# A change to a kernel

A Trainium2 kernel in raw Bass. Each change is traced through the code before it is run; then its result is given, and at the end why.

## The inputs

From the reference program:

~~~python
D_MODEL = 1024
BATCH = 1
SEQ = 1024
DEPTH = 1
DEC_BATCH = 8
DEC_SEQ = 8
PAST_LEN = 1024
PAGE_SIZE = 128
D_CONV = D_MODEL // 2
CONV_WIDTH = 3
N_HEADS = 8
HEAD_DIM = 64
D_ATT = N_HEADS * HEAD_DIM
D_FF = 4 * D_MODEL
Q_BLOCK = 128
RMS_EPS = 1e-6
SB_BIAS_INIT = -8.0
SPLIT_POINTS = (D_CONV, 2 * D_CONV, 3 * D_CONV,
                3 * D_CONV + D_ATT, 3 * D_CONV + 2 * D_ATT, 3 * D_CONV + 3 * D_ATT,
                3 * D_CONV + 3 * D_ATT + D_MODEL)
D_IN = 3 * D_CONV + 3 * D_ATT + 2 * D_MODEL
kernel_name = "hybrid_shortconv_stickbreaking_step"
_drawn_inputs = setup_inputs
def setup_inputs(seed: int = 0) -> dict:
    key = jax.random.key(seed)
    ks = jax.random.split(key, 20)
    n_pages = PAST_LEN // PAGE_SIZE
    n_used = DEC_BATCH * n_pages
    n_pool = n_used + n_used // 4
    f32 = jnp.float32
    x_prompt = jax.random.normal(ks[0], (BATCH, SEQ, D_MODEL), f32)
    x_sample = jax.random.normal(ks[1], (DEC_BATCH, DEC_SEQ, D_MODEL), f32)
    cache_k = jax.random.normal(ks[2], (DEPTH, n_pool, PAGE_SIZE, N_HEADS, HEAD_DIM), f32)
    cache_v = jax.random.normal(ks[3], (DEPTH, n_pool, PAGE_SIZE, N_HEADS, HEAD_DIM), f32)
    state_conv = jax.random.normal(ks[4], (DEPTH, DEC_BATCH, CONV_WIDTH - 1, D_CONV), f32)
    page_table = jax.random.permutation(ks[5], n_pool)[:n_used].astype(jnp.int32).reshape(DEC_BATCH, n_pages)
    norm1_w = 1.0 + 0.02 * jax.random.normal(ks[6], (DEPTH, D_MODEL), f32)
    w_in = jax.random.normal(ks[7], (DEPTH, D_MODEL, D_IN), f32) * D_MODEL ** -0.5
    conv_w = jax.random.normal(ks[8], (DEPTH, CONV_WIDTH, D_CONV), f32) * CONV_WIDTH ** -0.5
    w_proj_conv = jax.random.normal(ks[9], (DEPTH, D_CONV, D_MODEL), f32) * D_CONV ** -0.5
    w_proj_attn = jax.random.normal(ks[10], (DEPTH, D_ATT, D_MODEL), f32) * D_ATT ** -0.5
    att_bias = SB_BIAS_INIT + 0.1 * jax.random.normal(ks[16], (DEPTH, N_HEADS), f32)
    w_out = jax.random.normal(ks[11], (DEPTH, D_MODEL, D_MODEL), f32) * D_MODEL ** -0.5
    norm2_w = 1.0 + 0.02 * jax.random.normal(ks[12], (DEPTH, D_MODEL), f32)
    w_up = jax.random.normal(ks[13], (DEPTH, D_MODEL, D_FF), f32) * D_MODEL ** -0.5
    w_down = jax.random.normal(ks[14], (DEPTH, D_FF, D_MODEL), f32) * D_FF ** -0.5
    norm_f_w = 1.0 + 0.02 * jax.random.normal(ks[15], (D_MODEL,), f32)
    return {"x_prompt": x_prompt, "x_sample": x_sample, "cache_k": cache_k, "cache_v": cache_v,
            "state_conv": state_conv, "page_table": page_table, "norm1_w": norm1_w, "w_in": w_in,
            "conv_w": conv_w, "w_proj_conv": w_proj_conv, "w_proj_attn": w_proj_attn,
            "att_bias": att_bias, "w_out": w_out,
            "norm2_w": norm2_w, "w_up": w_up, "w_down": w_down, "norm_f_w": norm_f_w}
def setup_inputs(seed=0):
    import zlib
    import numpy as np
    out = dict(_drawn_inputs(seed))
    spreads = {}
    factors = {'cache_k': 5.94,
     'cache_v': 4.694,
     'w_proj_attn': 4.687,
     'att_bias': 8.0,
     'norm2_w': 3.39,
     'norm_f_w': 2.846}
    for name, (base, spread) in spreads.items():
        noise = np.random.default_rng([zlib.crc32(name.encode()), seed]).standard_normal(out[name].shape)
        drawn = base * np.exp(spread * noise) if base else spread * noise
        out[name] = __import__('jax').numpy.asarray(drawn.astype(out[name].dtype))
    for name, factor in factors.items():
        out[name] = (out[name] * factor).astype(out[name].dtype)
    return out
~~~

## The kernel

This version passes the check below. Parts that the changes do not touch are left out, as marked.

~~~python
from contextlib import ExitStack
import concourse.bass as bass
from concourse import mybir
F32 = mybir.dt.float32
F32R = mybir.dt.float32r
I32 = mybir.dt.int32
ALU = mybir.AluOpType
ACT = mybir.ActivationFunctionType
P = 128
EPS = 1e-6
Z_MAX = 40.0
MASKED = -1e30
Q, K, V, C, U, B = range(6)
GRAN = 4
N_CONST = 2
N_COLS_IN = 6
N_EARLY, N_STEPS = 5, 79
CONV_STEPS = 7
def ds(start, size):
    return bass.ds(start, size)
def hybrid_layer(nc, x_prompt, x_sample, cache_k, cache_v, state_conv, page_table, norm1_w, w_in, conv_w,
                 w_proj_conv, w_proj_attn, att_bias, w_out, norm2_w, w_up, w_down, norm_f_w,
                 y_prompt, y_sample, k_prompt, v_prompt, conv_prompt, k_sample, v_sample, conv_sample):
    _, SEQ, D = x_prompt.shape
    NSEQ, NEW, _ = x_sample.shape
    _, N_POOL, PAGE, NH, HD = cache_k.shape
    N_PAGES = page_table.shape[1]
    DC = state_conv.shape[3]
    D_FF = w_up.shape[2]
    SMP = NSEQ * NEW
    NTOK = SEQ + SMP
    KT = D // P
    NB = SEQ // P
    NPAIR = NH * HD // P
    PAST = N_PAGES * PAGE
    KEYS = PAST + SMP
    NQ = D_FF // D
    NITER = NSEQ // 2
    assert PAGE == P and 2 * HD == P and DC == NPAIR * P and NB == 8 and PAST == 8 * P and 2 * NEW * NSEQ == P
    CH = [(0, 364), (364, 728), (728, NTOK)]
    COL = {Q: 3 * DC, K: 3 * DC + D // 2, V: 3 * DC + D, C: DC, U: 2 * DC, B: 0}
    COL_GC, COL_GA = 3 * DC + 3 * NH * HD, 3 * DC + 3 * NH * HD + D
# ... lines 43 to 53 left out
    def rows(w):
        return w.rearrange("o (k p) n -> p (o k) n", p=P)
    win, wpc, wpa, wo, wup, wdn = map(rows, (w_in, w_proj_conv, w_proj_attn, w_out, w_up, w_down))
    ctx = ExitStack()
    with ctx:
        cursor = [(nc.sbuf_base + 31) // 32 * 32]
        def place(name, shape, dt, at=None):
            size = 4
            for n in shape[1:]:
                size *= n
            off = cursor[0] if at is None else at
            if at is None:
                cursor[0] += (size + 31) // 32 * 32
            return nc.alloc_sbuf_tensor_at(name, shape, dt, offset=off)
        ident = place("ident", [P, P], F32)
        identr = place("identr", [P, P], F32R)
        ones = place("ones", [P, P], F32)
        diag_cap = place("diag_cap", [P, P], F32)
        new_cap = place("new_cap", [P, NITER * SMP], F32)
        bias_p = place("bias_p", [P, NH], F32)
        bias_s = place("bias_s", [P, 1], F32)
        N_OLD = 2 * NSEQ
        N_END = 2 + 2 * NSEQ
        AT_CW = NPAIR * N_OLD
        AT_W2 = AT_CW + 3 * NPAIR
        N_COL = AT_W2 + KT
# ... lines 80 to 88 left out
        WIDE = KT * NTOK
# ... lines 90 to 104 left out
        CW = 364
# ... lines 106 to 108 left out
        CWB = -(-4 * CW // 32) * 32
        XIN = r4 + 4 * NTOK + CWB
# ... lines 111 to 115 left out
        NY = 3
# ... lines 117 to 121 left out
        ks = place("ks", [P, NPAIR * SMP], F32)
        vs = place("vs", [SMP, NPAIR * P], F32)
# ... lines 124 to 127 left out
        NV = 2 + SEQ + NSEQ * (2 + NEW)
        vcu = place("vcu", [P, NV], F32)
        NZ, NT = 4, 2
# ... lines 131 to 134 left out
        stage = [place(f"stage{s}", [P, GRAN * P], F32) for s in range(2)]
        otmp = place("otmp", [P, 2 * P], F32)
        ends = place("ends", [P, NPAIR * N_END], F32)
        assert cursor[0] <= nc.sbuf_usable_end, cursor[0] - nc.sbuf_usable_end
        cursor[0] = scratch
        cache = [place(f"cache{s}", [P, GRAN * NPAIR * P], F32) for s in range(4)]
        ROWS = NPAIR * 2 * NEW
        NWIN = 2 * NPAIR
        WIN = P + 2 * NEW
        qblk = place("qblk", [P, NWIN * WIN], F32)
        kct = [place(f"kct{s}", [P, NPAIR * 512], F32) for s in range(2)]
        zs_c = place("zs_c", [P, KEYS], F32)
        sp_s = place("sp_s", [P, KEYS], F32)
        swT = place("swT", [P, (N_PAGES + 1) * P], F32)
        so = [place(f"so{s}", [ROWS, NPAIR * P], F32) for s in range(2)]
        end_rows = place("end_rows", [NPAIR * N_END, P], F32)
        assert cursor[0] <= nc.sbuf_usable_end, cursor[0] - nc.sbuf_usable_end
        cursor[0] = r2
        xr = place("xr", [P, (NB + 1) * D], F32)
        sq0 = place("sq0", [P, D], F32)
        w1b = place("w1b", [P, D], F32)
        def f32(t):
            return t.bitcast(F32)
        def blocks(t, n=P):
            return t.rearrange("p (k n) -> p k n", n=n)
        ps = ctx.enter_context(nc.psum_tensor("ps", [P, 8 * 512], F32))
        X_BANK = [2 + 2 * (b % 3) for b in range(NB + 1)]
        def bank(b, a=0, e=512):
            return ps[:, b * 512 + a:b * 512 + e]
        ZB, TURN, AVB = 3, 5, 7
        credits = []
        def sem(name, credit=0):
            s = ctx.enter_context(nc.semaphore(name))
            if credit:
                credits.append((s, credit))
            return s
        consts_in = sem("consts_in")
        const_step = sem("const_step")
        w1_in, bias_in = sem("w1_in"), sem("bias_in")
# ... lines 174 to 198 left out
        ends_made, ends_turned, end_rows_made, ends_out = (sem(n) for n in ("ends_made", "ends_turned", "end_rows_made", "ends_out"))
        page_in = [sem(f"page_in{s}") for s in range(4)]
        page_used = sem("page_used", 4)
        qblk_zero, qblk_made = sem("qblk_zero"), sem("qblk_made")
        s_turned = sem("s_turned")
# ... lines 204 to 206 left out
        s_zc = sem("s_zc", 1)
        s_exp, s_sp, s_suffix, s_arg, s_w = (sem(n) for n in ("s_exp", "s_sp", "s_suffix", "s_arg", "s_w"))
        swt_made = sem("swt_made")
        so_full, so_copied, so_made = sem("so_full"), sem("so_copied"), sem("so_made", 2)
        b_hi, b_lo = sem("b_hi"), sem("b_lo")
# ... lines 212 to 227 left out
        UNITS = 2 * NB
        UNIT = [(h, t) for top in range(NB - 1, 0, -2) for h in range(2) for t in (top, top - 1)]
        def width(u):
            return (UNIT[u][1] + 1) * P
        def groups(u):
            n = width(u) // P
            return [(a, min(a + GRAN, n)) for a in range(0, n, GRAN)]
        def has(u):
            return 0 <= u < UNITS
        def is_pair_end(u):
            return has(u) and u % 2 == 1
# ... lines 239 to 259 left out
        FIRST, LAST = 2, UNITS + 3
        TAIL = UNITS - 1
        N_LATE = 8
        AHEAD = 0.95
        def work(n):
            return 4 * P + sum(width(u) for u in (n + 1, n - 1, n - 2, n - 3) if has(u))
        def nothing():
            pass
# ... lines 268 to 272 left out
            def dense_step():
                order.append(("dense", i, *next(dense)))
# ... lines 275 to 309 left out
        TURNS = [e for e in order if e[0] in ("k_out", "v_out", "turn")]
        turn_no = {e: n for n, e in enumerate(TURNS)}
        W_TURNS = [e for e in order if e[0] == "turn"]
        w_no = {e: n for n, e in enumerate(W_TURNS)}
        AVS = [e for e in order if e[0] == "av"]
        av_no = {e: n for n, e in enumerate(AVS)}
        assert UNITS % NZ == 0
        def both_turned(u, j):
            return av_no[("av", u[0], u[1] | 1, j)]
        N_DENSE = 18
        P1_DENSE = NPAIR * N_DENSE
        def chunk_read(eng, i, k, c):
            if k in (V, C):
                eng.wait_ge(dense_copied, i * 6 + 3 * (k - V) + c + 1)
            else:
                eng.wait_ge(dense_free, i * 12 + 3 * (k if k < V else k - 2) + c + 1 + 3)
        def bank_free(eng, i, k, c):
            if k == Q:
                eng.wait_ge(dense_free, i * 12 + c + 1)
            else:
                chunk_read(eng, i, k - 1, c)
        S_TURNS = 4 * GRAN + 3 + 2
        K_TURNS = 4 * GRAN
        BY_DVE = [t < 4 or t % 2 == 1 for t in range(4 * GRAN)]
        DVE_PAGES = sum(BY_DVE)
        ACT_PAGES = 4 * GRAN - DVE_PAGES
        def kct_copied(eng, j, t):
            if BY_DVE[t]:
                eng.wait_ge(kct_dve, j * DVE_PAGES + sum(BY_DVE[:t + 1]) + 2)
            else:
                eng.wait_ge(kct_act, j * ACT_PAGES + t + 1 - sum(BY_DVE[:t + 1]) + 2)
        def key_use(j):
            return 0 if isinstance(j, int) and j == 0 else j * 2 - 1
        def value_use(j, last):
            return 2 * NITER - 1 if last else j * 2 + 2
        def newest_keys(j, last):
            return j if last else j + 1
        def out_use(j):
            return 0 if isinstance(j, int) and j == 0 else j - 1
        def turns_before(j):
            return 0 if isinstance(j, int) and j == 0 else S_TURNS - K_TURNS
        def s_weights_turned(j, last):
            return j * S_TURNS + (K_TURNS if last else 2 * K_TURNS)
# ... lines 353 to 365 left out
        def apart(eng):
            eng.sem_inc(passed, 1)
        def p1a_done(eng):
            eng.wait_ge(o_made, NPAIR * NB)
            eng.wait_ge(dense_free, 12 * NPAIR + 3)
            eng.wait_ge(turned_used, len(AVS))
            for s in range(2):
                eng.wait_ge(stage_out[s], 48 * NPAIR + 1)
        block = ctx.enter_context(nc.Block())
        @block.sync
        def _(sp_):
            def weight_tile(slot, views, wait):
                sp_.wait_ge(w_split, wait)
                apart(sp_)
                dst = blocks(raw[slot])
                for half, view in enumerate(views):
                    sp_.dma_start(dst[:, half * 4:half * 4 + 4, :], view).then_inc(raw_in[slot], 16)
            def halves(w, k0, col):
                return [w[:, k0 + 4 * s:k0 + 4 * s + 4, ds(col, P)] for s in range(2)]
            sp_.dma_start(w1b[:, :], norm1_w.to_broadcast([P, D])).then_inc(w1_in, 16)
            for b in range(0, NB, 2):
                sp_.dma_start(blocks(xr, D)[:, b:b + 2, :], xp[:, b:b + 2, :]).then_inc(x_in[b // 2], 16)
            sp_.dma_start(xr[0:SMP, NB * D:(NB + 1) * D], xs).then_inc(x_in[NB // 2], 16)
            def store_rows(i, tile, j):
                s = (3 * (tile == V) + j) % 2
                sp_.wait_ge(stage_made, i * 6 + 3 * (tile == V) + j + 1)
                apart(sp_)
                prompt, sample = kv_out[tile]
                if j < 2:
                    sp_.dma_start(prompt[:, j * GRAN:(j + 1) * GRAN, ds(i * P, P)], blocks(stage[s])).then_inc(stage_out[s], 16)
                else:
                    sp_.dma_start(sample[:, ds(i * P, P)], stage[s][0:SMP, 0:P]).then_inc(stage_out[s], 16)
            def win_tile(n):
                if n < 6 * NPAIR:
                    i, k = n // 6, n % 6
                    weight_tile(k % 2, halves(win, 0, i * P + COL[k]), n + 1)
# ... lines 402 to 407 left out
                    store_rows(e[1], K, e[2])
                if e[0] == "v_out":
                    store_rows(e[1], V, e[2])
            with nc.allow_non_contiguous_dma(reason="small constants"):
                for n in range(P // NEW):
                    sp_.dma_start(bias_s[n * NEW:(n + 1) * NEW, :],
                                  att_bias[:, n % NH:n % NH + 1].to_broadcast([NEW, 1])).then_inc(bias_in, 16)
            sp_.wait_ge(consts_in, 16 * N_CONST)
            sp_.wait_ge(z_full, NPAIR * UNITS)
            def page_groups(j, src, use, first=False):
                for g in range(4):
                    if first and g == 2:
                        p1a_done(sp_)
                    sp_.wait_ge(page_used, use * 4 + g + 1)
                    apart(sp_)
                    numbers = [sp_.value_load(pages[0:1, ds(j * (2 * N_PAGES) + g * GRAN + n, 1)]) for n in range(GRAN)]
                    for n, page in enumerate(numbers):
                        sp_.dma_start(cache[g][:, n * NPAIR * P:(n + 1) * NPAIR * P].rearrange("p (o n) -> p o n", o=1),
                                      src[ds(page, 1), :, :].rearrange("o p n -> p o n")).then_inc(page_in[g], 16)
            page_groups(0, ck, 0, True)
            with sp_.Fori(0, NITER - 1) as j:
# ... lines 429 to 468 left out
            for s in range(2):
                sp_.wait_ge(stage_out[s], 16 * 3 * NPAIR + 1)
            sp_.wait_ge(ends_out, 16 * 2 * NPAIR)
        @block.gpsimd
        def _(pool):
# ... lines 474 to 476 left out
            steps = [0]
            def step(ins):
                steps[0] += 1
                ins.then_inc(const_step, 1)
                pool.wait_ge(const_step, steps[0])
# ... lines 482 to 489 left out
            def split(t2, s, used):
                pool.wait_ge(raw_in[s], t2 * 32 + 32)
                if used is not None:
                    pool.wait_ge(*used)
                apart(pool)
                g.tensor_copy(wh[s][:, :], raw[s][:, :]).then_inc(w_hi, 1)
                return s
            def split_lo(s, t):
                pool.wait_ge(w_hi, t + 1)
                apart(pool)
                g.tensor_tensor(wl[s][:, :], raw[s][:, :], f32(wh[s][:, :]), ALU.subtract).then_inc(w_split, 1)
            for t in range(2):
                split(0, t, None)
                split_lo(t, t)
            for n in range(P // NEW):
                cap = ones[:, 0:NEW] if n == 0 else ones[:, NEW:2 * NEW]
                step(g.memset(cap, 0.0))
                step(g.affine_select(out=cap, in_=cap, compare_op=ALU.is_gt, fill=1.0, base=-NEW * n,
                                     pattern=[[-1, NEW]], channel_multiplier=1))
                step(g.affine_select(out=cap, in_=cap, compare_op=ALU.is_ge, fill=1.0, base=NEW - 1 + NEW * n,
                                     pattern=[[0, NEW]], channel_multiplier=-1))
                if n:
                    step(g.tensor_tensor(ones[:, 0:NEW], ones[:, 0:NEW], cap, ALU.mult))
            step(g.tensor_scalar(ones[:, 0:NEW], ones[:, 0:NEW], MASKED, Z_MAX, ALU.mult, ALU.add))
            step(g.memset(new_cap[:, :], MASKED))
            for j in range(NITER):
                for n in range(2):
                    at = j * SMP + (2 * j + n) * NEW
                    step(g.tensor_copy(new_cap[n * ROWS:(n + 1) * ROWS, at:at + NEW], ones[n * ROWS:(n + 1) * ROWS, 0:NEW]))
            step(g.memset(ones[:, :], 1.0))
            with g.Fori(1, 3 * NPAIR) as j:
                for s in range(2):
                    split(j, s, (dense_done, j * 6 + 3 * s - 6 + 3))
                    split_lo(s, j * 2 + s)
            T0 = 3 * NPAIR
# ... lines 525 to 527 left out
            def p2_tile(j, n, used):
                split(j * 3 + (T0 + n // 2), n % 2, used)
                split_lo(n % 2, j * 6 + (2 * T0 + n))
            def p2_rest(j):
                p2_tile(j, 2, (gate_done, j * 12 + 3))
                p2_tile(j, 3, (gate_done, j * 12 + 6))
                p2_tile(j, 4, (proj_done, j * 6 + 3))
                p2_tile(j, 5, (gate_done, j * 12 + 9))
# ... lines 536 to 550 left out
        def _(pe):
            mm, tr = nc.tensor.matmul, nc.tensor.transpose
            def product(out, w, lo_w, ks, mov_h, mov_l, cols, first=True, last=True):
                n = len(ks)
                for a, k in enumerate(ks):
                    x = slice(k * NTOK + cols[0], k * NTOK + cols[1])
                    for m, (lhs, rhs) in enumerate(((w, mov_h), (w, mov_l), (lo_w, mov_h))):
                        ins = mm(out, lhs[:, k * P:(k + 1) * P], rhs[:, x], start=(first and a == 0 and m == 0),
                                 stop=(last and a == n - 1 and m == 2))
                return ins
            def width_of(c):
                return CH[c][1] - CH[c][0]
# ... lines 563 to 576 left out
            def turn_bank(e):
                n = turn_no[e]
                if n >= 2:
                    was = TURNS[n - 2]
                    if was[0] == "turn":
                        pe.wait_ge(tl_made, w_no[was] + 1)
                    else:
                        pe.wait_ge(stage_made, was[1] * 6 + 3 * (was[0] == "v_out") + was[2] + 1)
                return TURN + n % 2
# ... lines 586 to 658 left out
            def keys(j):
                for g in range(4):
                    n, half = g // 2, g % 2
                    pe.wait_ge(page_in[g], key_use(j) * 64 + 64)
                    for a in range(GRAN):
# ... lines 664 to 666 left out
                        else:
                            pe.wait_ge(so_made, out_use(j) * 2 + t + 1)
                        b = TURN + t % 2
                        for p in range(NPAIR):
                            ins = tr(bank(b, p * P, (p + 1) * P), cache[g][:, (a * NPAIR + p) * P:(a * NPAIR + p + 1) * P], ident[:, :])
                        ins.then_inc(s_turned, 1)
                        if g and a % 2:
                            logits(j, g - 1, a // 2)
                pe.wait_ge(new_z_read, j + 1)
                apart(pe)
                for w in range(NWIN):
                    if w == NWIN - 1:
                        logits(j, 3, 0)
                        logits(j, 3, 1)
                    p = w % NPAIR
                    ins = mm(bank(AVB, 0, SMP), qblk[:, w * P:(w + 1) * P], ks[:, p * SMP:(p + 1) * SMP],
                             start=(w == 0), stop=(w == NWIN - 1))
                ins.then_inc(new_z_full, 1)
            def logits(j, g, part):
                n, half = g // 2, g % 2
                if part == 0:
                    for engine in (True, False):
                        pages_of = [t for t in range(g * GRAN, (g + 1) * GRAN) if BY_DVE[t] == engine]
                        if pages_of:
                            kct_copied(pe, j, pages_of[-1])
                    if g == 0:
                        pe.wait_ge(s_zc, j + 1)
                        pe.wait_ge(qblk_made, j * 4 + 4)
                for p in range(2 * part, 2 * part + 2):
                    w = n * NPAIR + p
                    ins = mm(bank(ZB + half), qblk[:, w * P:(w + 1) * P], kct[g % 2][:, p * 512:(p + 1) * 512],
                             start=(w == 0), stop=(w == NWIN - 1))
                if part:
                    ins.then_inc(page_used, 1)
            def values(j, last):
                def turn_weights(t):
                    if t < 2:
                        kct_copied(pe, newest_keys(j, last), 4 * GRAN - 2 + t)
                    else:
                        pe.wait_ge(swt_made, j * 3 + 1)
                    apart(pe)
                    for b in range(GRAN * t, min(GRAN * (t + 1), N_PAGES + 1)):
                        m = P if b < N_PAGES else SMP
                        ins = tr(ps[0:m, (TURN + t % 2) * 512 + (b % GRAN) * P:(TURN + t % 2) * 512 + (b % GRAN) * P + P],
                                 zs_c[:, b * P:b * P + m], ident[:, :])
                    ins.then_inc(s_turned, 1)
                def page_sums(n, half):
                    g = 2 * n + half
                    if n == 0:
                        pe.wait_ge(swt_made, j * 3 + half + 1)
                    pe.wait_ge(page_in[g], value_use(j, last) * 64 + 64)
                    for a in range(GRAN):
                        at = (half * GRAN + a) * P + n * ROWS
                        ins = mm(ps[0:ROWS, n * 512:(n + 1) * 512], swT[:, at:at + ROWS],
                                 cache[g][:, a * NPAIR * P:(a + 1) * NPAIR * P], start=(half == 0 and a == 0), stop=False)
                    ins.then_inc(page_used, 1)
                def new_sum(n):
                    if n == 0:
                        pe.wait_ge(swt_made, j * 3 + 3)
                        apart(pe)
                    at = N_PAGES * P + n * ROWS
                    mm(ps[0:ROWS, n * 512:(n + 1) * 512], swT[0:SMP, at:at + ROWS], vs[:, :], start=False, stop=True).then_inc(so_full, 1)
                def turn_outputs(n):
                    pe.wait_ge(so_copied, j * 2 + n + 1)
                    apart(pe)
                    for p in range(NPAIR):
                        ins = tr(bank(TURN + n, p * ROWS, (p + 1) * ROWS), so[n][:, p * P:(p + 1) * P], ident[0:ROWS, 0:ROWS])
                    ins.then_inc(s_turned, 1)
                pe.wait_ge(s_w, j + 1)
                apart(pe)
                turn_weights(0)
                turn_weights(1)
                page_sums(0, 0)
                turn_weights(2)
                page_sums(0, 1)
                new_sum(0)
                page_sums(1, 0)
                turn_outputs(0)
                page_sums(1, 1)
                new_sum(1)
                turn_outputs(1)
            p1a_done(pe)
            pe.wait_ge(ends_made, 2 * NPAIR)
            tr(ps[0:NPAIR * N_END, 2 * 512:2 * 512 + P], ends[:, :], ident[:, :]).then_inc(ends_turned, 1)
            pe.wait_ge(ks_made, NPAIR)
            pe.wait_ge(v_made, 3 * NPAIR)
# ... lines 753 to 759 left out
            with pe.Fori(0, KT // 2) as j:
                for h in range(2):
                    for k in range(2):
                        n = 3 * h + k
                        pe.wait_ge(w_split, j * 6 + base + n + 1)
                        for c in range(3):
                            d = 6 * h + 3 * k + c
# ... lines 767 to 779 left out
            def plain_tile(slot, tile_no, first_step, mov_h, mov_l, ready=None):
                pe.wait_ge(w_split, tile_no)
                for c in range(3):
                    pe.wait_ge(step_free, first_step + c + 1)
                    if ready is not None:
                        pe.wait_ge(ready[0], ready[1] + c)
                    product(bank(3 * slot + c, 0, width_of(c)), wh[slot], wl[slot], range(KT), mov_h, mov_l, CH[c]).then_inc(step_done, 1)
            with pe.Fori(0, KT // 2) as j:
                for h in range(2):
                    def turn_x(g):
                        n = 3 * h + g
                        pe.wait_ge(xt_free, j * 6 + n + 1)
                        apart(pe)
                        for b in range(GRAN * g, min(GRAN * g + GRAN, NB + 1)):
                            m = P if b < NB else SMP
                            ins = tr(bank(6 + n % 2, (b % GRAN) * P, (b % GRAN) * P + m), xin[0:m, b * P:(b + 1) * P], ident[0:m, 0:m])
                        ins.then_inc(xt_turned, 1)
# ... lines 797 to 837 left out
        def _(act):
            A = nc.scalar.activation
# ... lines 840 to 847 left out
            def root(b):
                n, r = (P if b < NB else SMP), stat[b]
                act.wait_ge(x_in[b // 2], 16)
                if b == 0:
                    act.wait_ge(const_step, N_EARLY)
                else:
                    act.wait_ge(x_squared, b)
                A(sq0[0:n, :], xr[0:n, b * D:(b + 1) * D], ACT.Square, accum_out=r[0:n, 0:1]).then_inc(x_squared, 1)
                act.wait_ge(x_squared, b + 1)
                A(r[0:n, 1:2], r[0:n, 0:1], ACT.Sqrt, scale=1.0 / D, bias=eps[0:n, 0:1]).then_inc(x_root, 1)
# ... lines 858 to 887 left out
            for e in order:
# ... lines 889 to 913 left out
                elif e[0] == "turn":
# ... lines 915 to 921 left out
                    A(blocks(th[n % NT], 2 * P)[:, 0:z - a, x:x + P], blocks(bank(TURN + turn_no[e] % 2, 0, (z - a) * P)),
                      ACT.Copy).then_inc(th_made, 1)
                elif e[0] == "out":
                    _, i, u = e
# ... lines 926 to 929 left out
                    r, o = slice(h * HD, h * HD + HD), slice(HD - h * HD, 2 * HD - h * HD)
                    A(otmp[r, :], ps[o, AVB * 512:AVB * 512 + 2 * P], ACT.Copy).then_inc(otmp_made, 1)
            def keys(j, between=()):
                copy_keys(act, j, between, False, kct_act, lambda out, in_: A(out, in_, ACT.Copy))
            def softplus(j):
                act.wait_ge(s_zc, j + 1 + 1)
                A(sp_s[:, :], zs_c[:, :], ACT.Exp).then_inc(s_exp, 1)
                act.wait_ge(s_exp, j + 1)
                A(sp_s[:, :], sp_s[:, :], ACT.Ln, bias=1.0).then_inc(s_sp, 1)
            def weights(j):
                act.wait_ge(s_arg, j + 1)
                A(zs_c[:, :], zs_c[:, :], ACT.Exp).then_inc(s_w, 1)
            def values(j, last):
                for t in range(3):
                    n = P if t < 2 else SMP
                    w = 512 if t < 2 else P
                    act.wait_ge(s_turned, s_weights_turned(j, last) + t + 1)
                    A(swT[0:n, t * 512:t * 512 + w], ps[0:n, (TURN + t % 2) * 512:(TURN + t % 2) * 512 + w], ACT.Copy).then_inc(swt_made, 1)
                for n in range(2):
                    act.wait_ge(so_full, j * 2 + n + 1)
                    A(so[n][:, :], ps[0:ROWS, n * 512:(n + 1) * 512], ACT.Copy).then_inc(so_copied, 1)
            p1a_done(act)
            act.wait_ge(ends_turned, 1)
            A(end_rows[:, :], ps[0:NPAIR * N_END, 2 * 512:2 * 512 + P], ACT.Copy).then_inc(end_rows_made, 1)
            act.wait_ge(end_rows_made, 1)
            for i in range(NPAIR):
                new, own = AT_CW + i * 2, i * N_OLD
                act.dma_start(cp[:, i * P:(i + 1) * P], end_rows[new:new + 2, :]).then_inc(ends_out, 16)
                act.dma_start(cs[:, i * P:(i + 1) * P], end_rows[own:own + N_OLD, :]).then_inc(ends_out, 16)
            keys(0)
            with act.Fori(0, NITER - 1) as j:
                keys(j + 1, ((4, softplus), (7, weights)))
                values(j, False)
            softplus(NITER - 1)
            weights(NITER - 1)
            values(NITER - 1, True)
            act.wait_ge(so_made, 2 * NITER + 2)
            for k in range(KT):
                A(bh[:, k * NTOK:(k + 1) * NTOK], br[:, k * NTOK:(k + 1) * NTOK], ACT.Copy).then_inc(b_hi, 1)
            act.wait_ge(ends_out, 16 * 2 * NPAIR)
            with act.Fori(0, KT // 2) as j:
                for h in range(2):
                    for k in range(2):
                        for c in range(3):
                            d = 6 * h + 3 * k + c
                            act.wait_ge(gate_done, j * 12 + d + 1)
# ... lines 976 to 978 left out
            for c in range(3):
                (a, z) = CH[c]
                act.wait_ge(m_made, 3 * KT - 3 + c + 1 + 3)
                for k in (slice(0, KT // 2), slice(KT // 2, KT)):
                    A(blocks(mh, NTOK)[:, k, a:z], blocks(mg, NTOK)[:, k, a:z], ACT.Copy).then_inc(m_hi, 1)
            act.wait_ge(m_lo, 6)
            with act.Fori(0, KT // 2) as j:
                for h in range(2):
                    f = j * 2 + h
                    for g in range(3):
# ... lines 989 to 991 left out
                        apart(act)
                        A(x1[:, ds(f * NTOK + g * 512, w)], bank(6 + n % 2, 0, w), ACT.Copy).then_inc(xt_free, 1)
                    for c in range(3):
                        n, (a, z) = 3 * h + c, CH[c]
                        act.wait_ge(step_free, j * 6 + n + 1 + 6)
                        apart(act)
                        A(yh[:, ds(f * NTOK + a, z - a)], x1[:, ds(f * NTOK + a, z - a)], ACT.Copy, scale=w2c[:, ds(f, 1)]).then_inc(y_hi, 1)
                        act.wait_ge(ssq_made, j * 6 + n + 1)
                        apart(act)
# ... lines 1001 to 1027 left out
        def _(v):
            V_ = nc.vector
            v.wait_ge(const_step, N_EARLY)
            V_.tensor_copy(identr[:, :], ident[:, :]).then_inc(identr_made, 1)
            def scale_rows(b):
                n, r = (P if b < NB else SMP), stat[b]
                v.wait_ge(x_root, b + 1)
                V_.reciprocal(r[0:n, 2:3], r[0:n, 1:2]).then_inc(x_rec, 1)
                v.wait_ge(x_rec, b + 1)
                V_.scalar_tensor_tensor(out=xr[0:n, b * D:(b + 1) * D], in0=xr[0:n, b * D:(b + 1) * D], scalar=r[0:n, 2:3],
                                        in1=w1b[0:n, :], op0=ALU.mult, op1=ALU.mult).then_inc(x_scaled, 1)
# ... lines 1039 to 1049 left out
            SB = 2 + SEQ
# ... lines 1051 to 1108 left out
            for e in order:
# ... lines 1110 to 1125 left out
                elif e[0] == "suffix":
                    u = e[2]
                    W = width(u)
# ... lines 1129 to 1142 left out
                elif e[0] == "v_out":
# ... lines 1144 to 1146 left out
                    if e[2] < 2:
                        src = stage[s][:, :].rearrange("p (b h d) -> p b h d", h=2, d=HD)
                        dst = vhl[:, e[2] * GRAN * 2 * P:(e[2] + 1) * GRAN * 2 * P].rearrange("p (b h x d) -> p b h x d", h=2, x=2, d=HD)
                        for h in range(2):
                            V_.tensor_copy(dst[:, :, h, h, :], src[:, :, h, :]).then_inc(vh_made, 1)
                        v.wait_ge(vh_made, i * 4 + 2 * e[2] + 2)
                        V_.tensor_tensor(dst[:, :, 0, 1, :], src[:, :, 0, :], f32(dst[:, :, 0, 0, :]), ALU.subtract)
                        V_.tensor_tensor(dst[:, :, 1, 0, :], src[:, :, 1, :], f32(dst[:, :, 1, 1, :]), ALU.subtract).then_inc(v_made, 1)
                    else:
                        V_.tensor_copy(vs[:, ds(i * P, P)], stage[s][0:SMP, 0:P]).then_inc(v_made, 1)
                elif e[0] == "out":
                    u = e[2]
# ... lines 1159 to 1161 left out
                    V_.tensor_tensor(br[r, ds(i * NTOK + (4 * NTOK + t // 2 * (2 * P)), 2 * P)], ps[r, AVB * 512:AVB * 512 + 2 * P],
                                     otmp[r, :], ALU.add).then_inc(o_made, 1)
            evac(NPAIR - 1, N_DENSE - 1)
            def own_q(j):
                for n in range(2):
                    for h in range(2):
                        r = slice(h * HD, h * HD + HD)
                        dst = qblk[r, n * NPAIR * WIN:(n + 1) * NPAIR * WIN].rearrange("p (w x) -> p w x", x=WIN)[:, :, h * NEW:h * NEW + NEW]
                        src = qs[r, :].rearrange("p (w x) -> p w x", x=SMP)[:, :, ds(j * (2 * NEW) + n * NEW, NEW)]
                        V_.tensor_copy(dst, src).then_inc(qblk_made, 1)
            def capped(j):
                v.wait_ge(new_z_full, j + 1)
                V_.scalar_tensor_tensor(out=zs_c[:, PAST:KEYS], in0=bank(AVB, 0, SMP), scalar=bias_s[:, 0:1],
                                        in1=new_cap[:, ds(j * SMP, SMP)], op0=ALU.add, op1=ALU.min).then_inc(new_z_read, 1)
                V_.tensor_scalar(zs_c[:, 0:PAST], ps[:, ZB * 512:ZB * 512 + PAST], bias_s[:, 0:1], Z_MAX,
                                 ALU.add, ALU.min).then_inc(s_zc, 1)
            def keys(j, between=()):
                copy_keys(v, j, between, True, kct_dve, lambda out, in_: V_.tensor_copy(out, in_))
            def suffix(j):
                rev = sp_s[:, :][:, ::-1]
                v.wait_ge(s_sp, j + 1)
                V_.tensor_tensor_scan(rev, rev, rev, 0.0, ALU.add, ALU.bypass).then_inc(s_suffix, 1)
                v.wait_ge(s_suffix, j + 1)
                V_.tensor_tensor(zs_c[:, :], zs_c[:, :], sp_s[:, :], ALU.subtract).then_inc(s_arg, 1)
            def values(j, last):
                for n in range(2):
                    v.wait_ge(s_turned, s_weights_turned(j, last) + 3 + n + 1)
                    for h in range(2):
                        r = slice(h * HD, h * HD + HD)
                        step_ = ROWS + 2 * NEW
                        src = ps[r, (TURN + n) * 512:(TURN + n) * 512 + NPAIR * step_].rearrange("p (w x) -> p w x", x=step_)[:, :, h * NEW:h * NEW + NEW]
                        dst = blocks(br[r, :], NTOK)[:, NPAIR:2 * NPAIR, ds(j * (2 * NEW) + (SEQ + n * NEW), NEW)]
                        ins = V_.tensor_copy(dst, src)
                    ins.then_inc(so_made, 1)
            p1a_done(v)
            v.wait_ge(bias_in, 16 * (P // NEW))
            v.wait_ge(const_step, N_STEPS)
            V_.memset(qblk[:, :], 0.0).then_inc(qblk_zero, 1)
            v.wait_ge(qblk_zero, 1)
            v.wait_ge(qs_made, NPAIR)
# ... lines 1202 to 1216 left out
            with v.Fori(0, KT // 2) as j:
                for h in range(2):
                    for c in range(3):
# ... lines 1220 to 1223 left out
                        v.wait_ge(gate_free, j * 12 + 6 * h + c + 3 + 1 + 2)
                        V_.tensor_tensor(m, bank(2 + 2 * (d % 2), 0, w), sgc[:, a:z], ALU.mult).then_inc(gated_c, 1)
                        V_.tensor_tensor(sga[:, a:z], bank(3 + 2 * (d % 2), 0, w), sga[:, a:z], ALU.mult).then_inc(gated_a, 1)
                        v.wait_ge(gated_c, j * 6 + d + 1)
# ... lines 1228 to 1260 left out
                    def low(n):
                        a, z = CH[n % 3]
                        y = ds((j * 2 + n // 3) * NTOK + a, z - a)
                        v.wait_ge(h_hi, g * (3 * KT) + j * 6 + n + 1)
                        V_.tensor_tensor(hl[:, y], ts_[n % 2][:, 0:z - a], f32(hh[:, y]), ALU.subtract).then_inc(h_lo, 1)
# ... lines 1266 to 1289 left out
INPUTS = ["x_prompt", "x_sample", "cache_k", "cache_v", "state_conv", "page_table", "norm1_w", "w_in", "conv_w",
          "w_proj_conv", "w_proj_attn", "att_bias", "w_out", "norm2_w", "w_up", "w_down", "norm_f_w"]
def kernel(**inputs):
# ... lines 1293 to 1303 left out
    for name in INPUTS:
        a = np.ascontiguousarray(inputs[name])
        arrays["in_" + name] = a
        args.append(nc.dram_tensor("in_" + name, a.shape, mybir.dt.from_np(a.dtype), kind="ExternalInput").ap())
    for name, shape in shapes:
        args.append(nc.dram_tensor("out_" + name, shape, F32, kind="ExternalOutput").ap())
# ... lines 1310 to 1313 left out
~~~

## The check

Each version is built for the chip and then run in the instruction-level simulator with its race detector on. The run must end, and the outputs must be finite and agree with the reference within bounds. A version can fail by a data race, a semaphore race, a deadlock, NaN or inf, wrong values, a read of memory that it has not written, or a refusal by the build. The simulator fills memory that was never written with NaN and refuses most reads of bytes that still belong to an earlier tile. The race detector takes semaphore waits and drains, with what follows from them, as order. Queue order serves between TensorE's matmuls and transposes, except in the row-tile case below; on another engine it does not order a compute instruction's write after an earlier compute instruction's read, whatever the distance. It also counts as data races, when nothing orders them, two engines on one PSUM bank and 32-partition quadrant, reads included; two matmuls from different row tiles of one tiling mode into one bank and quadrant; and two Pool instructions in which different Q7 cores both read or both write the same 16 partitions, the cores being counted from each operand's start partition. A wait on an engine's compute instruction covers its earlier compute instructions. Most reads of SBUF or PSUM bytes last written under another tensor's name are refused, padding included.

## Change 1, to the kernel above

~~~diff
--- before.py
+++ after.py
@@ -14,7 +14,7 @@
 GRAN = 4
 N_CONST = 2
 N_COLS_IN = 6
-N_EARLY, N_STEPS = 5, 79
+N_EARLY, N_STEPS = 5, 78
 CONV_STEPS = 7
 def ds(start, size):
     return bass.ds(start, size)
@@ -138,15 +138,13 @@
         assert cursor[0] <= nc.sbuf_usable_end, cursor[0] - nc.sbuf_usable_end
         cursor[0] = scratch
         cache = [place(f"cache{s}", [P, GRAN * NPAIR * P], F32) for s in range(4)]
-        ROWS = NPAIR * 2 * NEW
-        NWIN = 2 * NPAIR
-        WIN = P + 2 * NEW
-        qblk = place("qblk", [P, NWIN * WIN], F32)
+        TILE = 4 * NEW
+        qblk = place("qblk", [P, 2 * NPAIR * TILE], F32)
         kct = [place(f"kct{s}", [P, NPAIR * 512], F32) for s in range(2)]
         zs_c = place("zs_c", [P, KEYS], F32)
         sp_s = place("sp_s", [P, KEYS], F32)
         swT = place("swT", [P, (N_PAGES + 1) * P], F32)
-        so = [place(f"so{s}", [ROWS, NPAIR * P], F32) for s in range(2)]
+        so = [place(f"so{s}", [P, P], F32) for s in range(2)]
         end_rows = place("end_rows", [NPAIR * N_END, P], F32)
         assert cursor[0] <= nc.sbuf_usable_end, cursor[0] - nc.sbuf_usable_end
         cursor[0] = r2
@@ -411,7 +409,7 @@
             with nc.allow_non_contiguous_dma(reason="small constants"):
                 for n in range(P // NEW):
                     sp_.dma_start(bias_s[n * NEW:(n + 1) * NEW, :],
-                                  att_bias[:, n % NH:n % NH + 1].to_broadcast([NEW, 1])).then_inc(bias_in, 16)
+                                  att_bias[:, n // 4 * 2 + n % 2:n // 4 * 2 + n % 2 + 1].to_broadcast([NEW, 1])).then_inc(bias_in, 16)
             sp_.wait_ge(consts_in, 16 * N_CONST)
             sp_.wait_ge(z_full, NPAIR * UNITS)
             def page_groups(j, src, use, first=False):
@@ -501,21 +499,24 @@
             for t in range(2):
                 split(0, t, None)
                 split_lo(t, t)
-            for n in range(P // NEW):
-                cap = ones[:, 0:NEW] if n == 0 else ones[:, NEW:2 * NEW]
+            def cap_of(n):
+                return ones[:, n * NEW:(n + 1) * NEW]
+            for m in range(P // NEW):
+                n = m // 2 % 2
+                cap = cap_of(n) if m in (0, 2) else cap_of(2)
                 step(g.memset(cap, 0.0))
-                step(g.affine_select(out=cap, in_=cap, compare_op=ALU.is_gt, fill=1.0, base=-NEW * n,
+                step(g.affine_select(out=cap, in_=cap, compare_op=ALU.is_gt, fill=1.0, base=-NEW * m,
                                      pattern=[[-1, NEW]], channel_multiplier=1))
-                step(g.affine_select(out=cap, in_=cap, compare_op=ALU.is_ge, fill=1.0, base=NEW - 1 + NEW * n,
+                step(g.affine_select(out=cap, in_=cap, compare_op=ALU.is_ge, fill=1.0, base=NEW - 1 + NEW * m,
                                      pattern=[[0, NEW]], channel_multiplier=-1))
-                if n:
-                    step(g.tensor_tensor(ones[:, 0:NEW], ones[:, 0:NEW], cap, ALU.mult))
-            step(g.tensor_scalar(ones[:, 0:NEW], ones[:, 0:NEW], MASKED, Z_MAX, ALU.mult, ALU.add))
+                if m not in (0, 2):
+                    step(g.tensor_tensor(cap_of(n), cap_of(n), cap, ALU.mult))
+            step(g.tensor_scalar(ones[:, 0:2 * NEW], ones[:, 0:2 * NEW], MASKED, Z_MAX, ALU.mult, ALU.add))
             step(g.memset(new_cap[:, :], MASKED))
             for j in range(NITER):
                 for n in range(2):
                     at = j * SMP + (2 * j + n) * NEW
-                    step(g.tensor_copy(new_cap[n * ROWS:(n + 1) * ROWS, at:at + NEW], ones[n * ROWS:(n + 1) * ROWS, 0:NEW]))
+                    step(g.tensor_copy(new_cap[:, at:at + NEW], cap_of(n)))
             step(g.memset(ones[:, :], 1.0))
             with g.Fori(1, 3 * NPAIR) as j:
                 for s in range(2):
@@ -670,34 +671,32 @@
                         for p in range(NPAIR):
                             ins = tr(bank(b, p * P, (p + 1) * P), cache[g][:, (a * NPAIR + p) * P:(a * NPAIR + p + 1) * P], ident[:, :])
                         ins.then_inc(s_turned, 1)
-                        if g and a % 2:
-                            logits(j, g - 1, a // 2)
+                        if g and a == 1:
+                            logits(j, g - 1)
                 pe.wait_ge(new_z_read, j + 1)
                 apart(pe)
-                for w in range(NWIN):
-                    if w == NWIN - 1:
-                        logits(j, 3, 0)
-                        logits(j, 3, 1)
-                    p = w % NPAIR
-                    ins = mm(bank(AVB, 0, SMP), qblk[:, w * P:(w + 1) * P], ks[:, p * SMP:(p + 1) * SMP],
-                             start=(w == 0), stop=(w == NWIN - 1))
+                for n in range(2):
+                    if n:
+                        logits(j, 3)
+                    for p in range(NPAIR):
+                        ins = mm(ps[p * TILE:(p + 1) * TILE, AVB * 512:AVB * 512 + SMP], own_queries(n, p), ks[:, p * SMP:(p + 1) * SMP],
+                                 start=(n == 0), stop=(n == 1))
                 ins.then_inc(new_z_full, 1)
-            def logits(j, g, part):
+            def own_queries(n, p):
+                return qblk[:, (n * NPAIR + p) * TILE:(n * NPAIR + p + 1) * TILE]
+            def logits(j, g):
                 n, half = g // 2, g % 2
-                if part == 0:
-                    for engine in (True, False):
-                        pages_of = [t for t in range(g * GRAN, (g + 1) * GRAN) if BY_DVE[t] == engine]
-                        if pages_of:
-                            kct_copied(pe, j, pages_of[-1])
-                    if g == 0:
-                        pe.wait_ge(s_zc, j + 1)
-                        pe.wait_ge(qblk_made, j * 4 + 4)
-                for p in range(2 * part, 2 * part + 2):
-                    w = n * NPAIR + p
-                    ins = mm(bank(ZB + half), qblk[:, w * P:(w + 1) * P], kct[g % 2][:, p * 512:(p + 1) * 512],
-                             start=(w == 0), stop=(w == NWIN - 1))
-                if part:
-                    ins.then_inc(page_used, 1)
+                for engine in (True, False):
+                    pages_of = [t for t in range(g * GRAN, (g + 1) * GRAN) if BY_DVE[t] == engine]
+                    if pages_of:
+                        kct_copied(pe, j, pages_of[-1])
+                if g == 0:
+                    pe.wait_ge(s_zc, j + 1)
+                    pe.wait_ge(qblk_made, j * 4 + 4)
+                for p in range(NPAIR):
+                    ins = mm(ps[p * TILE:(p + 1) * TILE, (ZB + half) * 512:(ZB + half + 1) * 512], own_queries(n, p),
+                             kct[g % 2][:, p * 512:(p + 1) * 512], start=(n == 0), stop=(n == 1))
+                ins.then_inc(page_used, 1)
             def values(j, last):
                 def turn_weights(t):
                     if t < 2:
@@ -716,22 +715,24 @@
                         pe.wait_ge(swt_made, j * 3 + half + 1)
                     pe.wait_ge(page_in[g], value_use(j, last) * 64 + 64)
                     for a in range(GRAN):
-                        at = (half * GRAN + a) * P + n * ROWS
-                        ins = mm(ps[0:ROWS, n * 512:(n + 1) * 512], swT[:, at:at + ROWS],
-                                 cache[g][:, a * NPAIR * P:(a + 1) * NPAIR * P], start=(half == 0 and a == 0), stop=False)
+                        for p in range(NPAIR):
+                            at = (half * GRAN + a) * P + p * TILE
+                            ins = mm(ps[p * TILE:(p + 1) * TILE, n * 512:n * 512 + P], swT[:, at:at + TILE],
+                                     cache[g][:, (a * NPAIR + p) * P:(a * NPAIR + p + 1) * P], start=(half == 0 and a == 0), stop=False)
                     ins.then_inc(page_used, 1)
                 def new_sum(n):
                     if n == 0:
                         pe.wait_ge(swt_made, j * 3 + 3)
                         apart(pe)
-                    at = N_PAGES * P + n * ROWS
-                    mm(ps[0:ROWS, n * 512:(n + 1) * 512], swT[0:SMP, at:at + ROWS], vs[:, :], start=False, stop=True).then_inc(so_full, 1)
+                    for p in range(NPAIR):
+                        at = N_PAGES * P + p * TILE
+                        ins = mm(ps[p * TILE:(p + 1) * TILE, n * 512:n * 512 + P], swT[0:SMP, at:at + TILE], vs[:, p * P:(p + 1) * P],
+                                 start=False, stop=True)
+                    ins.then_inc(so_full, 1)
                 def turn_outputs(n):
                     pe.wait_ge(so_copied, j * 2 + n + 1)
                     apart(pe)
-                    for p in range(NPAIR):
-                        ins = tr(bank(TURN + n, p * ROWS, (p + 1) * ROWS), so[n][:, p * P:(p + 1) * P], ident[0:ROWS, 0:ROWS])
-                    ins.then_inc(s_turned, 1)
+                    tr(bank(TURN + n, 0, P), so[n][:, :], ident[:, :]).then_inc(s_turned, 1)
                 pe.wait_ge(s_w, j + 1)
                 apart(pe)
                 turn_weights(0)
@@ -947,7 +948,7 @@
                     A(swT[0:n, t * 512:t * 512 + w], ps[0:n, (TURN + t % 2) * 512:(TURN + t % 2) * 512 + w], ACT.Copy).then_inc(swt_made, 1)
                 for n in range(2):
                     act.wait_ge(so_full, j * 2 + n + 1)
-                    A(so[n][:, :], ps[0:ROWS, n * 512:(n + 1) * 512], ACT.Copy).then_inc(so_copied, 1)
+                    A(so[n][:, :], ps[:, n * 512:n * 512 + P], ACT.Copy).then_inc(so_copied, 1)
             p1a_done(act)
             act.wait_ge(ends_turned, 1)
             A(end_rows[:, :], ps[0:NPAIR * N_END, 2 * 512:2 * 512 + P], ACT.Copy).then_inc(end_rows_made, 1)
@@ -964,9 +965,9 @@
             weights(NITER - 1)
             values(NITER - 1, True)
             act.wait_ge(so_made, 2 * NITER + 2)
+            act.wait_ge(ends_out, 16 * 2 * NPAIR)
             for k in range(KT):
                 A(bh[:, k * NTOK:(k + 1) * NTOK], br[:, k * NTOK:(k + 1) * NTOK], ACT.Copy).then_inc(b_hi, 1)
-            act.wait_ge(ends_out, 16 * 2 * NPAIR)
             with act.Fori(0, KT // 2) as j:
                 for h in range(2):
                     for k in range(2):
@@ -1166,7 +1167,8 @@
                 for n in range(2):
                     for h in range(2):
                         r = slice(h * HD, h * HD + HD)
-                        dst = qblk[r, n * NPAIR * WIN:(n + 1) * NPAIR * WIN].rearrange("p (w x) -> p w x", x=WIN)[:, :, h * NEW:h * NEW + NEW]
+                        own = n * 2 * NEW + h * NEW
+                        dst = qblk[r, n * NPAIR * TILE:(n + 1) * NPAIR * TILE].rearrange("p (w x) -> p w x", x=TILE)[:, :, own:own + NEW]
                         src = qs[r, :].rearrange("p (w x) -> p w x", x=SMP)[:, :, ds(j * (2 * NEW) + n * NEW, NEW)]
                         V_.tensor_copy(dst, src).then_inc(qblk_made, 1)
             def capped(j):
@@ -1188,8 +1190,8 @@
                     v.wait_ge(s_turned, s_weights_turned(j, last) + 3 + n + 1)
                     for h in range(2):
                         r = slice(h * HD, h * HD + HD)
-                        step_ = ROWS + 2 * NEW
-                        src = ps[r, (TURN + n) * 512:(TURN + n) * 512 + NPAIR * step_].rearrange("p (w x) -> p w x", x=step_)[:, :, h * NEW:h * NEW + NEW]
+                        own = n * 2 * NEW + h * NEW
+                        src = ps[r, (TURN + n) * 512:(TURN + n) * 512 + P].rearrange("p (w x) -> p w x", x=TILE)[:, :, own:own + NEW]
                         dst = blocks(br[r, :], NTOK)[:, NPAIR:2 * NPAIR, ds(j * (2 * NEW) + (SEQ + n * NEW), NEW)]
                         ins = V_.tensor_copy(dst, src)
                     ins.then_inc(so_made, 1)
~~~

### Trace

1. Hunks in diff order.
 - `N_STEPS` goes 79 to 78.
 - `ROWS`, `NWIN`, `WIN` go. `TILE` = 32, `qblk` is [128, 256], `so` is [128, 128] twice. Later scratch tensors slide down.
 - `bias_s` takes another head index.
 - Pool builds two caps in `ones`, with scratch in columns 16:24, and copies all rows into `new_cap`.
 - `logits` loses its parts. Logits and new-key products go to quadrants of banks 3, 4 and 7.
 - Value sums go to quadrants of banks 0 and 1. One output transpose per sequence goes to banks 5 and 6.
 - ACT copies 128 rows to `so`, and the `ends_out` wait moves ahead of the `bh` copies.
 - DVE `own_q` and `values` take new column offsets.

2. Step count: does 78 match? The old text gave 16*3 + 15 + 1 + 1 + 8 + 1 = 74, plus 5 early, which is 79. The new one gives 16*3 + 14 (m other than 0 and 2) + 1 + 1 + 8 + 1 = 73, plus 5, which is 78. `v.wait_ge(const_step, N_STEPS)` is met exactly at the final `memset(ones, 1.0)`.

3. Caps. m=0 and m=2 build columns 0:8 and 8:16 directly. m=1 uses 16:24 and multiplies into `cap_of(0)`; m=3 into `cap_of(1)`; m=15 has n = 7%2 = 1. For block m, rows 8m..8m+7 hold 0 where the column is below the row offset, and 1 elsewhere. Rows of the other sequence stay 1 through every product. After `MASKED`, `Z_MAX` the allowed entries are 40 and the rest about -1e30. `new_cap[:, at:at + NEW]` for j=0 takes columns 0:8 and 8:16; for j=3, 192+48=240:248 and 248:256. Disjoint columns, with foreign rows masked. Every operation goes through `step`, whose wait covers the Q7 cores; all operands start at partition 0. The last memset sets all of `ones` to 1.0, the 24 used columns included.

4. Row meaning is p*32 + n*16 + h*8 + t. For `bias_s` block 5 (row 40): p=1, n=0, h=1, head 3; the new formula gives 5//4*2 + 1 = 3. Block 15 gives 6+1 = 7, in range.

5. `qblk`: is each read byte written under this name? `V_.memset(qblk[:, :], 0.0)` covers all 256 columns and `qblk_zero` is awaited. `own_q` writes within each 32-column tile at own = 0, 8, 16, 24 for (n,h) = (0,0), (0,1), (1,0), (1,1). Positions repeat each j, so the zeros survive. Four increments per j match `qblk_made, j * 4 + 4`. The site that calls `own_q` for later j is left out; the last PE readers of `qblk` still carry `new_z_full`, as their final instruction.

6. Logits. g=0 writes bank 3, quadrants 0..3, `start` true; g=2 accumulates there; g=1 and g=3 do the same in bank 4. Could one `start` clear another group's bits? The Trainium skill's PSUM page says the clear covers the bank times the written quadrants; M=32 at 32p touches one quadrant. The tile of sequence 0 adds zeros to rows 16..31, and the reverse, so sums are right. Bank 7 also starts at n=0 in each quadrant and accumulates at n=1, with `logits(j, 3)` elsewhere in between.

7. Timing of `logits`. It now runs whole at a=1 of the following group. It waits for the copy of page 4g-1; that page was turned before, and the copy needs no later turn among the printed lines (`copy_keys` is left out). g=0 still waits for `s_zc` before overwriting bank 3. `page_used` still rises once per group, four per j, now earlier; its cache slot was last read by transposes already queued, and the skill's TensorE page states matmuls complete in program order. `kct[g%2]` reuse: logits(g-2) stands ahead of the first turn of group g in both versions, so a `s_turned` wait on that turn covers it.

8. Matmul legality. Outputs start at partitions 0, 32, 64, 96 with M=32. Does 96 break a rule? The skill's TensorE page lists 0/32/64/96 as tile positions and measures a 4×4 packing, so column group 3 is usable. Row operands start at 0, with K=128, and K=64 only in `new_sum`. These are not two different row tiles of one mode: each starts at row 0, and the sizes differ.

9. Values. For n=0, half=0, a=0, p=3: swT columns 96:128, cache columns 384:512, out rows 96:128, bank 0, columns 0:128, `start` true. a=1..3 and half=1 accumulate. `new_sum` adds `vs[:, p*128..]` and stops; `so_full` rises on p=3 only, which follows the other three. All 128 rows by 128 columns have been written, so ACT's `ps[:, n*512:n*512+P]` reads no stale cell. Foreign-sequence rows and the other head's columns hold finite unwanted sums, never selected.

10. Output turn. `so[n]` is [128,128] with the full `ident`; the result has (h,d) on partitions and rows along columns. DVE takes partitions h*64.. and columns p*32 + n*16 + h*8, matching the row meaning. dst is 4 blocks of 8, src 4×8. `s_turned` still rises 16+3+2 = 21 per j. Bank 5's earlier content was copied: `swt_made` j*3+3 was awaited in `new_sum(0)`. For bank 6 the second `swt_made` count was awaited in `page_sums(0, 1)`. Rewriting bank n in the next j follows `so_copied`, awaited by PE; rewriting `so[n]` follows the next `so_full`, queued after the transpose.

11. Layout. `qblk` shrinks 4608 to 1024 bytes and each `so` 2048 to 512, so `end_rows` drops 6656 bytes; the scratch range only shrinks. Does `end_rows` now meet a live tensor? Its bytes lay in the old scratch range, so nothing persistent is hit during the attention phase. `ends` may share bytes with moved tensors, but `kct`, `zs_c` and the rest are written after PE turns, queued behind PE's transpose of `ends`; `qblk` lies inside its own old range.

12. End of life of `end_rows`: DMAs read it until `ends_out` is full. If `bh` now covers it, the ACT copies would overwrite a DMA source; `act.wait_ge(ends_out, 16 * 2 * NPAIR)` now stands before them, 8 transfers of 16 = 128. Printed later phases descend from `b_hi`. Offsets of other late buffers are left out. `so`, `swT` and `cache` were last read before `s_turned`, which `so_made` covers.

13. Names: every printed use of `ROWS`, `NWIN` and `WIN` was replaced; `own_queries` is defined before `keys` is called.

14. Weighing: no printed line yields a fault. The riskiest new access is the set of writes at partition offsets 32p sharing a bank, closed by per-quadrant `start` flags and full coverage before the 128-row reads; next is `end_rows` beneath `bh`, closed by the moved wait. The remaining doubt is builder acceptance of offset 96 and left-out buffers. The forecast is a pass.

Verdict before the run: it passes the check (chance of passing: 80 in 100).

### Result

The version passed the check. It also gave the right result on a Trainium2 chip.

## Why change 1 passed

A near version failed with a data race:

~~~text
RaceCondition: Single-core race (core 0)
WRITE(bl_77) without proper synchronization with prior op READ(end_rows_130) that updates ends_out to 16, but this WRITE only waited on ends_out >= 0. The prior op is SDMA packets on HWDGE queue of Activation (qActDynamicHW) engines 0,1 (#8 on engine 0).
Prior Instruction I-7879 : ACT DMACopy wait:S[end_rows_made]>=1 out=[dt.float32@out_conv_prompt_set:[[512, 2], [1, 128]]] in=[dt.float32@end_rows_130_set+8192:[[128, 2], [1, 128]]] queue=qActDynamicHW mode=Copy oob_is_err=True cce_op=AluOpType.bypass single_packet=False ant_dge_precooked=True  update:S[ends_out]+=16
[cut]
~~~

From that version to this one:

~~~diff
--- before.py
+++ after.py
@@ -966,7 +966,7 @@
             values(NITER - 1, True)
             act.wait_ge(so_made, 2 * NITER + 2)
+            act.wait_ge(ends_out, 16 * 2 * NPAIR)
             for k in range(KT):
                 A(bh[:, k * NTOK:(k + 1) * NTOK], br[:, k * NTOK:(k + 1) * NTOK], ACT.Copy).then_inc(b_hi, 1)
-            act.wait_ge(ends_out, 16 * 2 * NPAIR)
             with act.Fori(0, KT // 2) as j:
                 for h in range(2):
~~~

The riskiest spot is the life of `end_rows` after the scratch range shrinks. `qblk` goes from 4608 to 1024 bytes per partition and each `so` from 2048 to 512, so `end_rows` starts 6656 bytes lower. ACT starts eight DMAs that read `end_rows`, each adding 16 to `ends_out`.

In the near version `act.wait_ge(ends_out, 16 * 2 * NPAIR)` stood after the `bh` copies. Their `b_hi` increments therefore carried no proof that the DMAs had finished. The message names a WRITE to `bl` that "only waited on ends_out >= 0", against an earlier READ of `end_rows`. The writer of `bl` is not printed; likely it waits on `b_hi`.

Here the wait, for 128, stands before the first `bh` copy, so whatever follows `b_hi` follows the DMA reads. The diff between the versions is that one moved line. The deciding rule comes from the message and the check: a compute instruction's overwrite of bytes that a DMA on an HWDGE queue reads needs a semaphore wait that covers the earlier DMA read. The Trainium skill's DMA page agrees that only the full count shows completion.

In the kernel before the change the late wait passed; likely the larger `qblk` and `so` kept `end_rows` off `bl`.

The quadrant matmuls also hold: `start=(n == 0)` clears bits only in the bank and quadrant written.

The trace in hindsight. The forecast was right. Step 12 decided it: the moved `ends_out` wait, 8 × 16 = 128, stands before the `bh` copies, and later phases descend from `b_hi`. Its "If `bh` now covers it" was a guess, because the late buffers' offsets are left out. Step 14 turned that into "`end_rows` beneath `bh`", which is likely false: the message names `bl`, likely protected through `b_hi`. `bh` likely does not overlap, since its earlier copies were not reported. The recounts hold: 79 and 78 steps, 6656 bytes, 21 turns per j. The pass settles the doubts about offset 96 and the left-out buffers, and the chip result was right too. Step 7 rested on `copy_keys`, which is left out.

To carry over. When a change shrinks scratch tensors so that a later-placed DMA source slides to other bytes, check that the wait on that DMA's full count stands before the first increment on which the later writers of those bytes depend.
